# A change to a kernel

A Trainium2 kernel in raw Bass. Each change is traced through the code before it is run; then its result is given, and at the end why.

## The inputs

From the reference program:

~~~python
D_MODEL = 1024
BATCH = 1
SEQ = 1024
DEPTH = 2
CHUNK = 64
N_EVEN = (DEPTH + 1) // 2
N_ODD = DEPTH // 2
RMS_EPS = 1e-6
RWKV_WIDTH = D_MODEL // 2
RWKV_HEAD_DIM = 64
RWKV_HEADS = RWKV_WIDTH // RWKV_HEAD_DIM
RWKV_DECAY_RANK = 64
RWKV_A_RANK = 64
RWKV_GATE_RANK = 128
RWKV_COLS = 3 * RWKV_WIDTH + RWKV_DECAY_RANK + RWKV_A_RANK + RWKV_GATE_RANK
RWKV_GN_EPS = 64e-5
LRU_WIDTH = D_MODEL // 2
LRU_BLOCKS = 8
LRU_BLOCK_DIM = LRU_WIDTH // LRU_BLOCKS
CONV_WIDTH = 4
LRU_C = 8.0
LRU_COLS = 2 * LRU_WIDTH
AB_COLS = RWKV_COLS + LRU_COLS
AB_MIX_WIDTH = RWKV_WIDTH + LRU_WIDTH
HGRN_WIDTH = D_MODEL
HGRN_EXPAND = 128
HGRN_HEADS = HGRN_WIDTH // HGRN_EXPAND
HGRN_COLS = 4 * HGRN_WIDTH
N_GROUPS = 4
EXPERTS_PER_GROUP = 8
N_EXPERTS = N_GROUPS * EXPERTS_PER_GROUP
TOP_K = 2
EXPERT_FF = 512
ROUTE_BLOCK = 128
kernel_name = "hybrid_rwkv7_rglru_hgrn2_hmoe"
~~~

The reference program's inputs, by name, type and shape:

~~~text
x: float32 [1, 1024, 1024]
norm_mix: float32 [2, 1024]
norm_ffn: float32 [2, 1024]
norm_final: float32 [1024]
ab_w_in: float32 [1, 1024, 2816]
rw_mu: float32 [1, 1792]
rw_w0: float32 [1, 512]
rw_w2: float32 [1, 64, 512]
rw_a0: float32 [1, 512]
rw_a2: float32 [1, 64, 512]
rw_g2: float32 [1, 128, 512]
rw_k_k: float32 [1, 512]
rw_k_a: float32 [1, 512]
rw_r_k: float32 [1, 8, 64]
rw_ln_w: float32 [1, 512]
rw_ln_b: float32 [1, 512]
lru_conv_w: float32 [1, 4, 512]
lru_conv_b: float32 [1, 512]
lru_w_a: float32 [1, 8, 64, 64]
lru_b_a: float32 [1, 512]
lru_w_x: float32 [1, 8, 64, 64]
lru_b_x: float32 [1, 512]
lru_lambda: float32 [1, 512]
ab_w_out: float32 [1, 1024, 1024]
c_w_in: float32 [1, 1024, 4096]
c_lower_bound: float32 [2, 1024]
c_norm_w: float32 [1, 1024]
c_w_out: float32 [1, 1024, 1024]
moe_w_group: float32 [2, 1024, 4]
moe_b_group: float32 [2, 4]
moe_w_expert: float32 [2, 1024, 32]
moe_b_expert: float32 [2, 32]
moe_w_gate: float32 [2, 32, 1024, 512]
moe_w_up: float32 [2, 32, 1024, 512]
moe_w_down: float32 [2, 32, 512, 1024]
~~~

## The kernel

This version passes the check below. Parts that the changes do not touch are left out, as marked.

~~~python
from contextlib import ExitStack, contextmanager
import concourse.bass as bass
from concourse import mybir
F32 = mybir.dt.float32
F32R = mybir.dt.float32r
I32 = mybir.dt.int32
U32 = mybir.dt.uint32
ALU = mybir.AluOpType
ACT = mybir.ActivationFunctionType
AX = mybir.AxisListType
P = 128
D = 1024
S = 1024
KT = D // P
TT = S // P
HALF = 512
# ... lines 17 to 23 left out
AB_TILES = AB_COLS // P
# ... lines 25 to 34 left out
def take(eng, sem, n=1):
    eng.wait_ge(sem, n)
    eng.sem_inc(sem, -n)
class Chain:
    def __init__(self, eng, sem):
        self.eng, self.sem, self.n = eng, sem, 0
# ... lines 41 to 45 left out
def phase(nc, c):
    with ExitStack() as ctx:
        held, sems, tag = ExitStack(), [], nc.next_id()
        def sem(name, by_pool_dma=False):
            if by_pool_dma:
                return c.ctx.enter_context(nc.semaphore(f"{name}_{tag}"))
            s = held.enter_context(nc.semaphore(f"{name}_{tag}"))
            sems.append(s)
            return s
        def sb(name, shape, dt=F32):
            return ctx.enter_context(nc.sbuf_tensor(f"{name}_{tag}", shape, dt))
# ... lines 57 to 70 left out
def mix_in(nc, c, a, proj, h_T, h_low, b):
# ... lines 72 to 78 left out
    SLOT = [T_XB, T_XB + 1, T_WA, T_GATE, T_GATE + 1, T_XB + 2, T_XB + 3, T_GATE + 2, T_GATE + 3,
# ... lines 80 to 87 left out
    with phase(nc, c) as (sem, sb):
# ... lines 89 to 101 left out
        kk_done, kk_squared, kk_summed, kk_max, kk_log, kk_root, mod_done, k_modded, b4_done, b3_done, b2_done, b4_used, done = (
# ... lines 103 to 122 left out
        ps = c.ps
# ... lines 124 to 127 left out
        with nc.Block() as block:
# ... lines 129 to 194 left out
            def _(pe):
                def turn(t):
                    pe.wait_ge(hn_ready, t + 1)
                    if t >= 2:
                        pe.wait_ge(h_low_done, t - 1)
                    for q in range(KT):
                        last = pe.transpose(ps[:, 4 + 2 * (t % 2) + q // 4, (q % 4) * P:(q % 4 + 1) * P], hn[:, t, q * P:(q + 1) * P],
                                            c.ident[:])
                    last.then_inc(turned, 1)
# ... lines 204 to 281 left out
            def _(act):
# ... lines 283 to 288 left out
                def high(t):
                    act.wait_ge(turned, t + 1)
                    bk = 4 + 2 * (t % 2)
                    act.copy(h_T[:, :, t * P:(t + 1) * P], ps[:, bk:bk + 2, :].rearrange("p b (k n) -> p (b k) n", k=4)).then_inc(h_high_done, 1)
                def weight_high(i):
# ... lines 294 to 296 left out
                    act.copy(wh[:, i % 2], wt[:]).then_inc(w_high, 1)
                def evac(i):
                    act.wait_ge(summed, i + 1)
                    into, src = proj[:, SLOT[i], :], flat(ps[:, bank(i):bank(i) + 2, :])
# ... lines 301 to 307 left out
                    if i >= V0:
                        act.wait_ge(done, i - V0 + 1)
                    if i in mixed_by:
                        act.activation(into, src, ACT.Identity, scale=mu_1[:, COLS[i]:COLS[i] + 1]).then_inc(copied, 1)
                    else:
                        act.copy(into, src).then_inc(copied, 1)
# ... lines 314 to 433 left out
                act.activation(flat(b.step[:]), flat(tmp[:]), ACT.Exp, scale=-RATE).then_inc(g_done, 1)
            @block.vector
            def _(dve):
                ch = Chain(dve, order)
                def mean_square(t):
                    dve.wait_ge(squared, t + 1)
                    dve.tensor_scalar(var[:, t:t + 1], ss[:, t:t + 1], 1.0 / D, EPS, ALU.mult, ALU.add).then_inc(var_ready, 1)
# ... lines 441 to 445 left out
                def low(t):
                    dve.wait_ge(h_high_done, t + 1)
                    bk, tok = 4 + 2 * (t % 2), slice(t * P, (t + 1) * P)
                    dve.tensor_tensor(h_low[:, :, tok], ps[:, bk:bk + 2, :].rearrange("p b (k n) -> p (b k) n", k=4),
                                      h_T[:, :, tok].bitcast(F32), ALU.subtract).then_inc(h_low_done, 1)
                def weight_low(i):
                    dve.wait_ge(w_high, i + 1)
                    dve.tensor_tensor(wl[:, i % 2], wt[:], wh[:, i % 2].bitcast(F32), ALU.subtract).then_inc(w_low, 1)
                def shift(i):
                    dve.wait_ge(copied, i + 1)
                    into, src = proj[:, SLOT[i], 1:S], flat(ps[:, bank(i):bank(i) + 2, :])[:, 0:S - 1]
# ... lines 457 to 505 left out
                def decay_sums(js):
# ... lines 507 to 517 left out
                    for j in js:
                        ch(dve.tensor_tensor(chunked(B2[j]), chunked(B2[j]), bcast(mid[:, j, :], 2, HD), ALU.subtract))
                        dve.tensor_tensor(ab[:, j, :], B2[j], ab[:, j, :], ALU.subtract).then_inc(first_ready, 1)
# ... lines 521 to 527 left out
                def key_parts(js):
                    for j in js:
                        dve.wait_ge(kk_root, j + 1)
                        ch(dve.tensor_tensor(kk[:, j, :], kk[:, j, :], B4[j], ALU.mult))
                        dve.sem_inc(kk_done_v, 1)
# ... lines 533 to 539 left out
                def queries(j):
                    dve.wait_ge(mixed, mixed_by[R0 + j])
                    dve.wait_ge(b2_done, j + 1)
                    dve.tensor_tensor(r[:, j, :], r[:, j, :], B2[j], ALU.mult).then_inc(done, 1)
# ... lines 544 to 588 left out
def rwkv_chunks(nc, c, a, proj, b):
# ... lines 590 to 596 left out
    with phase(nc, c) as (sem, sb):
# ... lines 598 to 611 left out
        early = c.w_out_rows[:].rearrange("p k n -> p (k n)")
# ... lines 613 to 631 left out
        ps = c.ps
# ... lines 633 to 637 left out
        ROWS = ((k, 2, 2), (v, 0, 0), (bb, 1, 1))
# ... lines 639 to 646 left out
        with nc.Block() as block:
# ... lines 648 to 658 left out
            def _(pe):
# ... lines 660 to 692 left out
                def rows(f, m):
                    src, bk, _ = ROWS[m]
# ... lines 695 to 867 left out
            def _(act):
                def tok_out(f, m):
                    act.wait_ge(rows_done, 3 * f + m + 1)
                    act.copy(tok[:, f % 3, ROWS[m][2]].rearrange("p i n -> p (i n)"), ps[:, ROWS[m][1], :]).then_inc(tok_ready, 1)
                def gram_out(f, ci):
# ... lines 873 to 875 left out
                    act.copy(LT[:, f % 2, ci * NPAIR:(ci + 1) * NPAIR].rearrange("p i m n -> p (i m n)"), ps[:, ci, :]).then_inc(lt_out, 1)
                def low_copy(f):
# ... lines 878 to 880 left out
                    act.copy(LW[:].rearrange("p i n -> p (i n)"), ps[:, 2, :]).then_inc(low_out, 1)
                def gram_k_out(f):
# ... lines 883 to 885 left out
                    act.copy(MT[:, f % 2].rearrange("p i m n -> p (i m n)"), ps[:, 0:2, :].rearrange("p b n -> p (b n)")).then_inc(mt_out, 1)
                def t1_out(f, lv):
                    act.wait_ge(t1_done, NLV * f + lv + 1)
                    act.copy(T1[:].rearrange("p i n -> p (i n)"), ps[:, 3, :]).then_inc(t1_copied, 1)
                def u_out(f, ci):
                    act.wait_ge(u_done, 2 * f + ci + 1)
                    act.copy(U[:, ci].rearrange("p j n -> p (j n)"), o_u).then_inc(u_copied, 1)
                def sa_out(f, ci):
                    act.wait_ge(sa_done, 2 * f + ci + 1)
                    act.copy(SA[:, ci].rearrange("p j n -> p (j n)"), o_sa).then_inc(sa_copied, 1)
                def y_out(f, ci):
                    act.wait_ge(y_done, 2 * f + ci + 1)
                    act.copy(y[:, :, chunk(f, ci)], o_y.rearrange("p (j n) -> p j n", j=NPAIR)).then_inc(y_copied, 1)
# ... lines 899 to 969 left out
            def _(dve):
# ... lines 971 to 1062 left out
                    if seq:
                        state(f - 1, 1)
# ... lines 1065 to 1071 stand in the diff
    NL = NG + NE
    GU, DN = FF * KT // D, FF // P
    NPC = 2 * GU + DN
    KP = KT // GU
    FAR = 8192.0
    with phase(nc, c) as (sem, sb):
# ... lines 1078 to 1082 left out
        wo_high, wo_low, y_high, y_low, y_used, projected, added = (
            sem(n) for n in ("wo_high", "wo_low", "y_high", "y_low", "y_used", "projected", "added"))
# ... lines 1085 to 1098 left out
        ps = c.ps
# ... lines 1100 to 1118 left out
        lay([f32("w_raw", NPC, D)],
            [f32("raw_first", 2 * GU, D), f32("hn", 2, D), f32("h_T", 2, KT, P)])
        lay([f32r("x_high", 2, KT, P), f32r("x_low", 2, KT, P)],
            [f32("at_pos", 2 * TT, P), f32("reach", 2 * TT, NBLK + 1), f32("at_block", 2 * TT, NBLK)],
            [f32("next_rows", 2, D), f32("next_gain", D), *(f32(n, TT) for n in ("next_sums", "next_var", "next_std", "next_rstd"))])
        lay([f32("hidden", FF), f32r("hidden_high", DN, P), f32r("hidden_low", DN, P)],
            [f32("w_router", KT, NL), f32("b_router", NL), f32("tokens_before", P), f32("iota", P), f32("iota_128", EPG),
             f32("block_bounds", NBLK + 1), f32("expert_rows_at", NE), f32("restart", NE, TT), f32("place", 2, TT),
             *(f32(n, TT) for n in ("square_sums", "var", "std", "rstd")), f32("logits", TT, NL),
             *(f32(n, TT) for n in ("gmax", "gsum", "ggate", "m1", "m2", "rden", "first")),
             *(f32(n, TT, NG) for n in ("g_shift", "g_sel", "g_tmp"))])
        lay([f32("y_rows", D)], [f32("gain_rows", D)])
        xg = sb("x_rows", [P, D])[:]
# ... lines 1132 to 1134 left out
        idx = sb("row_index", [P, 2], I32)
        raw, wh, wl, xh, xl = (at[n] for n in ("w_raw", "w_high", "w_low", "x_high", "x_low"))
# ... lines 1137 to 1142 stand in the diff
        ss, var, std, rstd, lg = (at[n] for n in ("square_sums", "var", "std", "rstd", "logits"))
        col = {n: at[n] for n in ("gmax", "gsum", "ggate", "m1", "m2", "rden", "first")}
# ... lines 1145 to 1151 left out
        hn2, gb2, ss2, var2, std2, rstd2 = (at[n] for n in ("next_rows", "next_gain", "next_sums", "next_var", "next_std", "next_rstd"))
# ... lines 1153 to 1159 left out
        with nc.Block() as block:
            @block.sync
            def _(sp):
                def expert(b):
                    return sp.value_load(block_expert[0:1, bass.ds(b, 1)], min_val=0, max_val=NE - 1)
                def split_done():
                    take(sp, low_made)
                    sp.sem_inc(w_ready, 1)
                def load(e, pieces, fresh=False):
                    for p in pieces:
                        if not fresh:
                            split_done()
                        w, k0, kn = (w_down, p - 2 * GU, 1) if p >= 2 * GU else ((w_gate, w_up)[p // GU], p % GU * KP, KP)
# ... lines 1173 to 1179 stand in the diff
                sp.dma_start(gb, gain.partition_broadcast(P)).then_inc(gain_in, 16)
                sp.dma_start(wr[:, :, 0:NG], a["moe_w_group"][layer].rearrange("(k p) g -> p k g", p=P)).then_inc(par_in, 16)
                sp.dma_start(wr[:, :, NG:NL], a["moe_w_expert"][layer].rearrange("(k p) g -> p k g", p=P)).then_inc(par_in, 16)
                sp.dma_start(bias[:, 0:NG], a["moe_b_group"][layer].partition_broadcast(P)).then_inc(par_in, 16)
                sp.dma_start(bias[:, NG:NL], a["moe_b_expert"][layer].partition_broadcast(P)).then_inc(par_in, 16)
# ... lines 1185 to 1191 stand in the diff
                    sp.wait_ge(rows_in[q], 16 * TT // 2)
                load(slice(0, 1), down_p, fresh=True)
# ... lines 1194 to 1206 left out
                for i in range(2 * TT):
# ... lines 1208 to 1211 left out
                    if i == 1:
                        sp.dma_start(gb2, next_gain.partition_broadcast(P)).then_inc(next_in, 16)
                for t in range(TT):
# ... lines 1215 to 1217 left out
                    else:
                        sp.wait_ge(combined, t + 1)
                        sp.dma_start(c.res_rows[t * P:(t + 1) * P, :], c.res[:, t, :]).then_inc(kept, 16)
# ... lines 1221 to 1226 left out
            def _(pool):
# ... lines 1228 to 1251 left out
                def gathered(arrival, landed):
                    pool.wait_ge(arrival, landed)
                    pool.sem_inc(x_ready, 1)
# ... lines 1255 to 1260 left out
                def scattered(arrival, landed):
                    pool.wait_ge(arrival, landed)
                    pool.sem_inc(y_free, 1)
# ... lines 1264 to 1277 left out
                pool.sem_inc(y_all, 1)
            @block.scalar
            def _(act):
                def y_part(t):
                    if t >= 2:
                        act.wait_ge(y_used, t - 1)
                    act.copy(xh[:, t % 2], y[:, :, t * P:(t + 1) * P]).then_inc(y_high, 1)
# ... lines 1285 to 1293 left out
                def turned_out(t):
# ... lines 1295 to 1297 left out
                    act.copy(h_T[:, t % 2, 0:4, :], ps[:, B_TR, :].rearrange("p (k n) -> p k n", k=4)).then_inc(copied_a, 1)
                def high(pieces, fresh=False):
                    for p in pieces:
# ... lines 1301 to 1303 left out
                        act.copy(wh[:, p, :], raw[:, p, :]).then_inc(high_made, 1)
                def x_high(q):
                    take(act, x_turned)
                    act.sem_inc(x_free, 1)
                    act.copy(xh[:, q], ps[:, B_X:B_X + 2, :].rearrange("p b (k n) -> p (b k) n", k=4)).then_inc(order_a, 1)
                    take(act, order_a)
                    act.sem_inc(xh_made, 1)
                    act.sem_inc(xh_ready, 1)
# ... lines 1312 to 1314 left out
                def hidden_high():
                    take(act, hid_turned)
                    act.copy(hh.rearrange("p k n -> p (k n)"), ps[:, B_H, :]).then_inc(order_a, 1)
                    take(act, order_a)
                    act.sem_inc(hh_made, 1)
                    act.sem_inc(hh_ready, 1)
                def y_out():
                    take(act, d_done)
                    take(act, y_free)
                    act.copy(yb.rearrange("p (b n) -> p b n", b=2), ps[:, B_Y:B_Y + 2, :]).then_inc(y_ready, 1)
                def step(q, first=False, last=False):
                    if not last:
                        high(range(0, 2))
                        x_high(1 - q)
                        high(range(2, GU))
                    silu()
                    if last:
                        take(act, w_free, 2 * GU)
                    else:
                        high(range(GU, 2 * GU))
                    high(down_p, fresh=first)
                    if not first:
                        y_out()
                    hidden_high()
# ... lines 1339 to 1349 left out
                def next_high(t):
                    act.wait_ge(next_turned, t + 1)
# ... lines 1352 to 1358 stand in the diff
                        take(act, raw_in[k], 16)
                    act.copy(wo_h[:, k, :], w_rows[:, k, :]).then_inc(wo_high, 1)
# ... lines 1361 to 1369 left out
                act.sem_inc(x_free, 1)
                act.sem_inc(y_free, 1)
# ... lines 1372 to 1378 left out
                step(0, first=True)
                with act.Fori(1, n):
                    step(1)
                    step(0)
                step(1, last=True)
# ... lines 1384 to 1392 left out
            def _(pe):
                def project(t, h):
                    if h == 0:
                        pe.wait_ge(y_low, t + 1)
                    if t >= 2:
                        pe.wait_ge(added, 2 * (t - 2) + h + 1)
# ... lines 1399 to 1405 stand in the diff
                            n += 1
                    ins.then_inc(projected, 1)
                def next_turn(t):
# ... lines 1409 to 1411 left out
                    for k in range(KT):
                        last = pe.transpose(ps[:, 2 * (t % 2) + k // 4, (k % 4) * P:(k % 4 + 1) * P], hn2[:, t % 2, k * P:(k + 1) * P],
                                            c.ident[:])
                    last.then_inc(next_turned, 1)
                def turn_rows(t):
# ... lines 1417 to 1420 left out
                    for h in range(2):
                        for k in range(4):
                            last = pe.transpose(ps[:, B_TR + h, k * P:(k + 1) * P],
                                                hn[:, t % 2, (4 * h + k) * P:(4 * h + k + 1) * P], c.ident[:])
# ... lines 1425 to 1474 left out
                def step(q, first=False, last=False):
                    take(pe, xh_ready)
                    take(pe, xl_ready)
                    gate_or_up(B_G, 0, q)
                    if not last:
                        turn_x(before=g_done)
                    gate_or_up(B_U, GU, q, before=g_done if last else None)
                    if first:
                        pe.drain().then_inc(u_done, 1)
                    else:
                        down(before=u_done)
                    turn_hidden(before=None if first else d_done)
                for t in range(TT):
# ... lines 1488 to 1491 left out
                    pe.sem_inc(y_used, 1)
# ... lines 1493 to 1524 left out
            def _(dve):
                ch = Chain(dve, order)
                def mean_square(t):
                    dve.wait_ge(squared, t + 1)
                    dve.tensor_scalar(var[:, t:t + 1], ss[:, t:t + 1], 1.0 / D, EPS, ALU.mult, ALU.add).then_inc(var_ready, 1)
                def y_rest(t):
# ... lines 1531 to 1533 left out
                    dve.tensor_tensor(xl[:, t % 2], y[:, :, t * P:(t + 1) * P], xh[:, t % 2].bitcast(F32), ALU.subtract).then_inc(y_low, 1)
# ... lines 1535 to 1545 left out
                def turned_out(t):
# ... lines 1547 to 1549 left out
                    dve.tensor_copy(h_T[:, t % 2, 4:8, :], ps[:, B_TR + 1, :].rearrange("p (k n) -> p k n", k=4)).then_inc(copied_v, 1)
# ... lines 1551 to 1555 left out
                    ch(dve.tensor_reduce(col["first"], hot, AX.X, ALU.min))
                    ch(dve.tensor_tensor(hot, hot, bcast(col["first"], 2, n), ALU.is_equal))
                def low(pieces):
                    for p in pieces:
                        take(dve, high_made)
                        dve.tensor_tensor(wl[:, p, :], raw[:, p, :], wh[:, p, :].bitcast(F32), ALU.subtract).then_inc(low_made, 1)
                def x_low(q):
                    take(dve, xh_made)
                    dve.tensor_tensor(xl[:, q], ps[:, B_X:B_X + 2, :].rearrange("p b (k n) -> p (b k) n", k=4),
                                      xh[:, q].bitcast(F32), ALU.subtract).then_inc(xl_ready, 1)
# ... lines 1566 to 1569 left out
                def hidden_low():
                    take(dve, hh_made)
                    dve.tensor_tensor(hl.rearrange("p k n -> p (k n)"), ps[:, B_H, :],
                                      hh.rearrange("p k n -> p (k n)").bitcast(F32), ALU.subtract).then_inc(hl_ready, 1)
                def step(q, last=False):
                    if not last:
                        low(range(0, 2))
                        x_low(1 - q)
                        low(range(2, 2 * GU))
                    hidden()
# ... lines 1580 to 1586 stand in the diff
                dve.wait_ge(gain_in, 16)
                for t in range(TT):
# ... lines 1589 to 1602 left out
                dve.tensor_tensor(gsh, g, bcast(col["gmax"], 2, NG), ALU.subtract).then_inc(group_shift, 1)
# ... lines 1604 to 1613 left out
                dve.tensor_tensor(col["m2"], col["m2"], col["m1"], ALU.subtract).then_inc(pair_shift, 1)
# ... lines 1615 to 1672 left out
                def combine(t):
# ... lines 1674 to 1682 left out
                    dve.sem_inc(combined, 1)
                def next_mean(t):
                    dve.wait_ge(next_squared, t + 1)
                    dve.tensor_scalar(var2[:, t:t + 1], ss2[:, t:t + 1], 1.0 / D, EPS, ALU.mult, ALU.add).then_inc(next_var, 1)
# ... lines 1687 to 1691 left out
                def next_low(t):
                    dve.wait_ge(high_done, t + 1)
                    b, tok = 2 * (t % 2), slice(t * P, (t + 1) * P)
                    dve.tensor_tensor(h_low[:, :, tok], ps[:, b:b + 2, :].rearrange("p b (k n) -> p (b k) n", k=4),
                                      h_high[:, :, tok].bitcast(F32), ALU.subtract).then_inc(low_done, 1)
                combine(0)
                dve.wait_ge(next_in, 16)
                for t in range(TT):
# ... lines 1700 to 1702 left out
                    if t and not last_norm:
                        next_low(t - 1)
# ... lines 1705 to 1711 stand in the diff
        names = ("par_in", "lb_order", "lb_exp", "masks_made", "order", "order_a",
                 "proj_done", "fq_ready", "v_ready", "g_ready", "head_done", "fg_ready", "lf_ready", "k_ready",
                 "diff_ready", "exp_ready", "level_ready", "step_ready", "kd_ready", "qe_ready", "bc_ready",
                 "v_turned", "v_rows_ready", "kd_turned", "kd_rows_ready", "ds_done", "s_ready", "score_ready",
                 "o_done", "sq_ready", "sq_summed", "var_ready", "rstd_ready", "tail_free", "o_read")
        s = {n: sem(n) for n in names}
# ... lines 1718 to 1725 stand in the diff
        KD, QE = sb("k_to_end", [P, S]), sb("q_from_start", [P, S])
        VR, KR = sb("v_rows", [P, TT, P]), sb("k_rows", [P, TT, P])
# ... lines 1728 to 1732 left out
        lb, lb1, nw = sb("lower_bound", [P, HEADS]), sb("one_minus_lb", [P, HEADS]), sb("norm_w", [P, HEADS])
        l0, l1, lm = (sb(n, [P, HEADS]) for n in ("lb0", "lb1_in", "lb_max"))
        ps = c.ps
# ... lines 1736 to 1755 left out
        with nc.Block() as block:
# ... lines 1757 to 1761 left out
            def _(sp):
                ORDER = (1, 0, 2, 3)
                sp.dma_start(wt[:], w_t[:, :, ORDER[0] * D:ORDER[0] * D + P]).then_inc(w_in, 16)
                for t, v in ((l0, lower_bound[0]), (l1, lower_bound[1]), (nw, norm_w)):
                    sp.dma_start(t[:], column(v)).then_inc(s["par_in"], 16)
                for m in range(1, 4):
                    take(sp, low_made)
                    sp.sem_inc(w_ready, 1)
                    sp.dma_start(wt[:], w_t[:, :, ORDER[m] * D:ORDER[m] * D + P]).then_inc(w_in, 16)
                with sp.Fori(1, HEADS) as h:
                    for m in range(4):
                        take(sp, low_made)
                        sp.sem_inc(w_ready, 1)
                        c0 = ORDER[m] * D
                        sp.dma_start(wt[:], w_t[:, :, bass.ds(h * P + c0, P)]).then_inc(w_in, 16)
# ... lines 1777 to 1782 stand in the diff
                    for m in range(4):
                        take(pe, w_ready)
                        take(pe, bank_free[m % 2])
                        for h in range(NH):
                            tok = slice(h * HALF, (h + 1) * HALF)
                            parts = [(wx, hx, k) for k in range(KT) for wx, hx in ((wh, h_T), (wh, h_low), (wl, h_T))]
# ... lines 1789 to 1801 left out
                def level_gram(lv):
# ... lines 1803 to 1807 left out
                    for n in range(TT):
# ... lines 1809 to 1813 left out
                        else:
                            for i in range(4):
                                at, m4 = n * P + 32 * i, m // 4
# ... lines 1817 to 1833 stand in the diff
                    gram(K[:], Q[:, par, :])
                    for lv in range(NL):
                        project(4)
                        take(pe, s["level_ready"])
                        level_gram(lv)
                    project(4)
                    take(pe, s["v_rows_ready"])
                    take(pe, s["kd_ready"])
                    turn(KD[:], s["kd_turned"])
                    project(8)
                    take(pe, s["kd_rows_ready"])
                    for n in range(TT):
                        last = pe.matmul(ps[:, 6 + n // 4, (n % 4) * P:(n % 4 + 1) * P], KR[:, n, :], VR[:, n, :], start=True, stop=True)
                    last.then_inc(s["ds_done"], 1)
                    project(8)
                    take(pe, s["s_ready"])
                    take(pe, s["qe_ready"])
                    for b in range(2):
                        take(pe, gram_free[b])
                    for n in range(TT):
                        o = ps[:, 4 + n // 4, (n % 4) * P:(n % 4 + 1) * P]
                        pe.matmul(o, VR[:, n, :], SC[:, n, :], start=True, stop=False)
                        last = pe.matmul(o, ST[:, n, :], QE[:, n * P:(n + 1) * P], start=False, stop=True)
                    last.then_inc(s["o_done"], 1)
                    project(8)
                    take(pe, s["sq_ready"])
                    for h in range(NH):
                        last = pe.matmul(ps[:, 6 + h, :], c.ones[:], KD[:, h * HALF:(h + 1) * HALF], start=True, stop=True)
# ... lines 1862 to 1875 stand in the diff
                for q in range(2):
                    act.sem_inc(bank_free[q], 1)
# ... lines 1878 to 1880 left out
                def high(m):
                    take(act, w_in, 16)
                    act.copy(wh[:, m % 2], wt[:]).then_inc(high_made, 1)
                def copy_out(m, par):
                    take(act, s["proj_done"])
                    src = pair(ps[:, 2 * (m % 2):2 * (m % 2) + 2, :])
                    if m == 0:
                        link(act.activation(F[:, par, :], src, ACT.Sigmoid))
                    elif m == 2:
                        link(act.copy(V[:, par, :], src))
                    else:
                        link(act.activation((Q if m == 1 else G)[:, par, :], src, ACT.Silu))
                    act.sem_inc(bank_free[m % 2], 1)
                    act.sem_inc(s[("fq_ready", "fq_ready", "v_ready", "g_ready")[m]], 1)
# ... lines 1895 to 1899 left out
                def log_f(par):
                    take(act, s["fg_ready"])
                    act.activation(F[:, par, :], F[:, par, :], ACT.Ln).then_inc(s["lf_ready"], 1)
# ... lines 1903 to 1905 left out
                    level_exp(0)
                    level_exp(1)
# ... lines 1908 to 1930 stand in the diff
                        copy_out(2, 1 - par)
# ... lines 1932 to 1939 stand in the diff
                    link(act.activation(F[:, par, :], F[:, par, :], ACT.Ln))
                    act.activation(F[:, par, :], F[:, par, :], ACT.Exp, scale=-0.5).then_inc(s["rstd_ready"], 1)
                    if more:
                        copy_out(3, 1 - par)
                        if ahead:
                            high(1)
                        v_rows()
# ... lines 1947 to 1957 left out
                with act.Fori(0, HEADS // 2 - 1):
                    step(0, True)
# ... lines 1960 to 1963 left out
            def _(dve):
# ... lines 1965 to 1967 left out
                def low(m):
                    take(dve, high_made)
                    dve.tensor_tensor(wl[:, m % 2], wt[:], wh[:, m % 2].bitcast(F32), ALU.subtract).then_inc(low_made, 1)
# ... lines 1971 to 1983 left out
                for b in range(2):
                    dve.sem_inc(gram_free[b], 1)
                dve.sem_inc(s["tail_free"], 1)
                dve.sem_inc(s["head_done"], 1)
                link(dve.memset(ST[:, 0, :], 0.0))
                link(dve.memset(SC[:], 0.0))
                def pick_diagonal():
                    for b in range(2):
# ... lines 1992 to 1994 left out
                        dve.sem_inc(gram_free[b], 1)
# ... lines 1996 to 2003 left out
                def picked(lv, n=1):
                    take(dve, s["order"], n)
                    dve.sem_inc(gram_free[lv % 2], 1)
                def diff(lv):
                    v, hw = level_view(BC[:], lv), HLEVELS[lv]
                    ref = v[:, :, hw - 1:hw].to_broadcast([P, S // (2 * hw), 2 * hw])
                    dve.tensor_tensor(level_view(E[:, lv % 4, :], lv), v, ref, ALU.subtract).then_inc(s["diff_ready"], 1)
                def scale(lv, par, behind=None):
                    take(dve, s["exp_ready"])
                    v, hw = level_view(E[:, lv % 4, :], lv), HLEVELS[lv]
                    kv, qv = level_view(K[:], lv), level_view(Q[:, par, :], lv)
                    dve.tensor_tensor(v[:, :, 0:hw], v[:, :, 0:hw], kv[:, :, 0:hw], ALU.mult).then_inc(s["order"], 1)
                    if behind is None:
# ... lines 2017 to 2020 left out
                def front(h, par):
                    take(dve, s["fq_ready"], 2)
                    link(dve.tensor_scalar(F[:, par, :], F[:, par, :], col(lb1, h), col(lb, h), ALU.mult, ALU.add))
                    link(dve.tensor_scalar(K[:], F[:, par, :], -1.0, 1.0, ALU.mult, ALU.add))
                    dve.sem_inc(s["fg_ready"], 1)
                    dve.sem_inc(s["k_ready"], 1)
                    take(dve, s["lf_ready"])
                    link(dve.tensor_tensor_scan(BC[:], reset[:], F[:, par, :], 0.0, ALU.mult, ALU.add))
# ... lines 2029 to 2034 stand in the diff
                    diff(3)
                    for lv in range(2, NL):
                        pick(lv - 2)
                        scale(lv, par, behind=lv - 2)
                        if more and lv == 5:
# ... lines 2040 to 2042 left out
                        if lv + 2 == NL:
                            bc = BC[:].rearrange("p (n q) -> p n q", q=P)
                            dve.tensor_tensor(KD[:].rearrange("p (n q) -> p n q", q=P), bc[:, :, P - 1:P].to_broadcast([P, TT, P]), bc,
                                              ALU.subtract).then_inc(s["diff_ready"], 1)
# ... lines 2047 to 2049 left out
                    picked(NL - 2)
                    pick(NL - 1)
# ... lines 2052 to 2057 stand in the diff
                        link(dve.scalar_tensor_tensor(out=ST[:, n + 1, :], in0=ST[:, n, :], scalar=step_decay[:, n:n + 1],
                                                      in1=ps[:, 6 + n // 4, (n % 4) * P:(n % 4 + 1) * P], op0=ALU.mult, op1=ALU.add))
                    dve.sem_inc(s["s_ready"], 1)
                    if more:
                        low(3)
# ... lines 2063 to 2068 stand in the diff
                    dve.sem_inc(s["tail_free"], 1)
                    if more:
                        scale(0, 1 - par)
                        scale(1, 1 - par)
                    take(dve, s["rstd_ready"])
                    link(dve.scalar_tensor_tensor(out=F[:, par, :], in0=pair(ps[:, 4:6, :]), scalar=col(nw, h), in1=F[:, par, :],
                                                  op0=ALU.mult, op1=ALU.mult))
                    for b in range(2):
                        dve.sem_inc(gram_free[b], 1)
                    take(dve, s["g_ready"])
                    link(dve.tensor_tensor(y_T[:, bass.ds(h, 1), :], F[:, par:par + 1, :], G[:, par:par + 1, :], ALU.mult))
                    dve.sem_inc(s["head_done"], 1)
                    if more and ahead:
# ... lines 2082 to 2094 left out
def trunk(nc, a, out):
    c = Chip()
    with ExitStack() as ctx:
        def sb(name, shape, dt=F32):
            return ctx.enter_context(nc.sbuf_tensor(name, shape, dt))
# ... lines 2100 to 2104 left out
        c.res_rows = nc.dram_tensor("residual_rows", [S, D], F32).ap()
        c.ident = sb("ident", [P, P])
        c.ones = sb("ones", [P, P])
        c.ps = ctx.enter_context(nc.psum_tensor("ps", [P, 8, HALF], F32))
        c.rows = nc.dram_tensor("h_rows", [S, D], F32).ap()
        c.ys = nc.dram_tensor("expert_rows", [2 * S, D], F32).ap()
        c.w_out_in = [ctx.enter_context(nc.semaphore(f"w_out_in{k}")) for k in range(KT)]
        with nc.sbuf_tensor("below_w_out", [P, 3 * KT, D], F32), nc.sbuf_tensor("w_out_rows", [P, KT, D], F32) as c.w_out_rows:
            pass
        with nc.sbuf_tensor("proj", [P, AB_TILES, S], F32) as proj, nc.sbuf_tensor("head_ones", [P, P], F32) as c.head_ones, ExitStack() as mix:
            def mb(name, shape):
                return mix.enter_context(nc.sbuf_tensor(name, shape, F32))
# ... lines 2117 to 2119 left out
            b.step = mb("step", [P, NPAIR, NCH])
# ... lines 2121 to 2124 left out
            with nc.sbuf_tensor("h_high", [P, KT, S], F32R) as h_T, nc.sbuf_tensor("h_low", [P, KT, S], F32R) as h_low:
                mix_in(nc, c, a, proj, h_T, h_low, b)
            rwkv_chunks(nc, c, a, proj, b)
        with ExitStack() as later:
            y_T = later.enter_context(nc.sbuf_tensor("y_T", [P, KT, S], F32))
# ... lines 2130 to 2137 stand in the diff
                clear_used(pool, c)
        c.used_before.close()
_INS = ["x", "norm_mix", "norm_ffn", "norm_final", "ab_w_in", "rw_mu", "rw_w0", "rw_w2", "rw_a0", "rw_a2", "rw_g2",
        "rw_k_k", "rw_k_a", "rw_r_k", "rw_ln_w", "rw_ln_b", "lru_conv_w", "lru_conv_b", "lru_w_a", "lru_b_a",
        "lru_w_x", "lru_b_x", "lru_lambda", "ab_w_out", "c_w_in", "c_lower_bound", "c_norm_w", "c_w_out",
        "moe_w_group", "moe_b_group", "moe_w_expert", "moe_b_expert", "moe_w_gate", "moe_w_up", "moe_w_down"]
def kernel(**inputs):
# ... lines 2145 to 2149 left out
    for name in _INS:
        v = np.ascontiguousarray(inputs[name])
        if name == "x":
            v = v.reshape(S, D)
        arrays["in_" + name] = v
        aps[name] = nc.dram_tensor("in_" + name, v.shape, mybir.dt.from_np(v.dtype), kind="ExternalInput").ap()
    out = nc.dram_tensor("out_y", [S, D], F32, kind="ExternalOutput").ap()
# ... lines 2157 to 2160 left out
~~~

## The check

Each version is built for the chip and then run in the instruction-level simulator with its race detector on. The run must end, and the outputs must be finite and agree with the reference within bounds. A version can fail by a data race, a semaphore race, a deadlock, NaN or inf, wrong values, a read of memory that it has not written, or a refusal by the build. The simulator fills memory that was never written with NaN and refuses most reads of bytes that still belong to an earlier tile.

## Change 1, to the kernel above

~~~diff
--- before.py
+++ after.py
@@ -1065,7 +1065,7 @@
                 state(NTURN - 1, 0)
                 for u in range(len(units)):
                     finish(u)
-def moe(nc, c, a, layer, y, w_out, next_gain, fetch=None, early=False, h_high=None, h_low=None, out=None):
+def moe(nc, c, a, layer, y, w_out, next_gain, fetch=None, early=False, split=None, h_high=None, h_low=None, out=None):
     gain = a["norm_ffn"][layer]
     last_norm = h_high is None
     w_gate, w_up, w_down = a["moe_w_gate"][layer], a["moe_w_up"][layer], a["moe_w_down"][layer]
@@ -1137,6 +1137,8 @@
         hid, hh, hl, yb = (at[n] for n in ("hidden", "hidden_high", "hidden_low", "y_rows"))
         wo_h, wo_l, hn, h_T, gb = (at[n] for n in ("wo_high", "wo_low", "hn", "h_T", "gain_rows"))
         w_rows = c.w_out_rows if early else raw
+        if split is not None:
+            wo_h, wo_l = split
         at_pos, reach, at_blk = at["at_pos"], at["reach"], at["at_block"]
         wr, bias, upper, it = (at[n] for n in ("w_router", "b_router", "tokens_before", "iota"))
         i128, bounds, e_rows, restart, place = (at[n] for n in ("iota_128", "block_bounds", "expert_rows_at", "restart", "place"))
@@ -1173,7 +1175,7 @@
                         src = w[e if isinstance(e, slice) else bass.ds(e, 1), k0 * P:(k0 + kn) * P].rearrange("e (p k) f -> p (e k) f", k=kn)
                         sp.dma_start(raw[:, p, :].rearrange("p (k f) -> p k f", k=kn), src).then_inc(raw_in[p], 16)
                 for k in range(KT):
-                    if not early:
+                    if not early and split is None:
                         sp.dma_start(raw[:, k, :], w_out[k * P:(k + 1) * P, :]).then_inc(raw_in[k], 16)
                     if fetch is not None:
                         sp.dma_start(c.res[:, k, :], fetch[k * P:(k + 1) * P, :]).then_inc(res_in[k], 16)
@@ -1185,7 +1187,8 @@
                 for t in range(TT):
                     sp.wait_ge(hn_ready, t + 1)
                     sp.dma_start(c.rows[t * P:(t + 1) * P, :], hn[:, t % 2, :]).then_inc(rows_in[t % 2], 16)
-                    sp.wait_ge(wo_low, t + 1)
+                    if split is None:
+                        sp.wait_ge(wo_low, t + 1)
                     load(slice(0, 1), [t], fresh=True)
                 sp.wait_ge(summed, TT)
                 for q in range(2):
@@ -1352,7 +1355,7 @@
                     b = 2 * (t % 2)
                     act.copy(h_high[:, :, t * P:(t + 1) * P], ps[:, b:b + 2, :].rearrange("p b (k n) -> p (b k) n", k=4)).then_inc(high_done, 1)
                 y_part(0)
-                for k in range(KT):
+                for k in range(KT if split is None else 0):
                     if early:
                         act.wait_ge(c.w_out_in[k], 16)
                     else:
@@ -1399,7 +1402,7 @@
                     n = 0
                     for ys, wp, ready in ((xh, wo_h, wo_high), (xl, wo_h, None), (xh, wo_l, wo_low)):
                         for k in range(KT):
-                            if t == 0 and h == 0 and ready is not None:
+                            if t == 0 and h == 0 and ready is not None and split is None:
                                 pe.wait_ge(ready, k + 1)
                             ins = pe.matmul(ps[:, B_P + 2 * (t % 2) + h, :], ys[:, t % 2, k, :], wp[:, k, h * HALF:(h + 1) * HALF],
                                             start=n == 0, stop=n == 3 * KT - 1)
@@ -1580,7 +1583,7 @@
                     low(down_p)
                     hidden_low()
                 y_rest(0)
-                for k in range(KT):
+                for k in range(KT if split is None else 0):
                     dve.wait_ge(wo_high, k + 1)
                     dve.tensor_tensor(wo_l[:, k, :], w_rows[:, k, :], wo_h[:, k, :].bitcast(F32), ALU.subtract).then_inc(wo_low, 1)
                 y_rest(1)
@@ -1705,7 +1708,7 @@
                     next_rows(t)
                 if not last_norm:
                     next_low(TT - 1)
-def hgrn(nc, c, w, lower_bound, norm_w, h_T, h_low, y_T):
+def hgrn(nc, c, w, lower_bound, norm_w, h_T, h_low, y_T, w_out):
     w_t = w.rearrange("(k p) m -> p k m", p=P)
     NL = len(HLEVELS)
     with phase(nc, c) as (sem, sb):
@@ -1718,8 +1721,13 @@
         w_in, high_made, low_made, w_ready = sem("w_in"), sem("high_made"), sem("low_made"), sem("w_ready")
         bank_free = [sem("bank_free0"), sem("bank_free1")]
         gram_done, gram_free = [sem("gram_done0"), sem("gram_done1")], [sem("gram_free0"), sem("gram_free1")]
+        RING = 5
+        with nc.sbuf_tensor("w_out_ring", [P, RING, D], F32) as ring:
+            pass
         wt = sb("w_tiles", [P, KT, P])
         wh, wl = sb("w_high", [P, 2, KT, P], F32R), sb("w_low", [P, 2, KT, P], F32R)
+        w_dead, out_high, out_low = sem("w_dead"), sem("out_high"), sem("out_low")
+        out_in = [sem(f"out_in{k}") for k in range(KT)]
         Q, G, V, F = c.head_rows
         K, BC = sb("k", [P, S]), sb("cum_log_f", [P, S])
         E = sb("level_ops", [P, 4, S])
@@ -1777,6 +1785,11 @@
                 take(sp, low_made)
                 sp.sem_inc(w_ready, 1)
                 sp.wait_ge(s["par_in"], 48)
+                sp.wait_ge(w_dead, 1)
+                for k in range(KT):
+                    if k >= RING:
+                        sp.wait_ge(out_low, k - RING + 1)
+                    sp.dma_start(ring[:, k % RING, :], w_out[k * P:(k + 1) * P, :]).then_inc(out_in[k], 16)
             @block.tensor
             def _(pe):
                 def projection():
@@ -1817,17 +1830,23 @@
                                 last = pe.matmul(ps[32 * i:32 * i + 32, 4 + b, n * HD + 16 * i:n * HD + 16 * (i + 1)],
                                                  e[:, at:at + 32], later[:, n * m + i * m4:n * m + (i + 1) * m4, :], start=True, stop=True)
                     last.then_inc(gram_done[b], 1)
-                def turn(src, done):
+                def turn(src, done, first=None):
                     for n in range(TT):
                         last = pe.transpose(ps[:, 6 + n // 4, (n % 4) * P:(n % 4 + 1) * P], src[:, n * P:(n + 1) * P], c.ident[:])
+                        if n == 0 and first is not None:
+                            last.then_inc(first, 1)
                     last.then_inc(done, 1)
-                def turn_v(par):
+                def turn_v(par, first=None):
                     take(pe, s["v_ready"])
                     take(pe, s["tail_free"])
-                    turn(V[:, par, :], s["v_turned"])
-                def step(par, more):
+                    turn(V[:, par, :], s["v_turned"], first)
+                def step(par, more, final=False):
                     ahead = projection() if more else iter(())
+                    if not more:
+                        take(pe, bank_free[0])
                     def project(n):
+                        if not more:
+                            pe.matmul(ps[:, 0, :], c.ident[:], Q[:, par, 0:HALF], start=True, stop=True)
                         for _ in range(3 * n):
                             next(ahead, None)
                     take(pe, s["k_ready"])
@@ -1862,14 +1881,14 @@
                     last.then_inc(s["sq_summed"], 1)
                     project(9)
                     if more:
-                        turn_v(1 - par)
+                        turn_v(1 - par, w_dead if final else None)
                 for _ in projection():
                     pass
                 turn_v(0)
                 with pe.Fori(0, HEADS // 2 - 1):
                     step(0, True)
                     step(1, True)
-                step(0, True)
+                step(0, True, final=True)
                 step(1, False)
             @block.scalar
             def _(act):
@@ -1908,23 +1927,35 @@
                 def v_rows():
                     take(act, s["v_turned"])
                     act.copy(VR[:].rearrange("p t n -> p (t n)"), pair(ps[:, 6:8, :])).then_inc(s["v_rows_ready"], 1)
+                def row_high(*ks):
+                    for k in ks:
+                        act.wait_ge(out_in[k], 16)
+                        act.copy(h_T[:, k, :], ring[:, k % RING, :]).then_inc(out_high, 1)
                 def step(par, more, ahead=True):
                     level_exp(2)
                     level_exp(3)
                     level_exp(4)
+                    if not more:
+                        row_high(0)
                     level_exp(5)
+                    if not more:
+                        row_high(1)
                     if more:
                         take(act, s["head_done"])
                         copy_out(0, 1 - par)
                         high(2)
                     for lv in range(6, NL):
                         level_exp(lv)
+                    if not more:
+                        row_high(2)
                     take(act, s["diff_ready"])
                     act.activation(KD[:], KD[:], ACT.Exp).then_inc(s["exp_ready"], 1)
                     act.activation(QE[:], BC[:], ACT.Exp).then_inc(s["exp_ready"], 1)
                     if more:
                         copy_out(1, 1 - par)
                         high(3)
+                    if not more:
+                        row_high(3, 4)
                     take(act, s["kd_turned"])
                     act.copy(KR[:].rearrange("p t n -> p (t n)"), pair(ps[:, 6:8, :])).then_inc(s["kd_rows_ready"], 1)
                     if more:
@@ -1932,8 +1963,12 @@
                         log_f(1 - par)
                         if ahead:
                             high(0)
+                    if not more:
+                        row_high(5, 6)
                     take(act, s["o_done"])
                     act.activation(KD[:], pair(ps[:, 4:6, :]), ACT.Square).then_inc(s["sq_ready"], 1)
+                    if not more:
+                        row_high(7)
                     if more:
                         first_exps()
                     take(act, s["var_ready"])
@@ -2029,6 +2064,10 @@
                     dve.sem_inc(s["bc_ready"], 1)
                     diff(0)
                     diff(1)
+                def row_low(*ks):
+                    for k in ks:
+                        dve.wait_ge(out_high, k + 1)
+                        dve.tensor_tensor(h_low[:, k, :], ring[:, k % RING, :], h_T[:, k, :].bitcast(F32), ALU.subtract).then_inc(out_low, 1)
                 def step(h, par, more, ahead=True):
                     pick_diagonal()
                     diff(2)
@@ -2052,6 +2091,8 @@
                     picked(NL - 1)
                     take(dve, s["exp_ready"])
                     dve.tensor_tensor(QE[:], QE[:], Q[:, par, :], ALU.mult).then_inc(s["qe_ready"], 1)
+                    if not more:
+                        row_low(0, 1)
                     take(dve, s["ds_done"])
                     take(dve, s["step_ready"])
                     for n in range(TT - 1):
@@ -2063,6 +2104,8 @@
                         front(h + 1, 1 - par)
                         if ahead:
                             low(0)
+                    if not more:
+                        row_low(*range(2, KT))
                     take(dve, s["sq_summed"])
                     link(dve.tensor_scalar(F[:, par, :], pair(ps[:, 6:8, :]), 1.0 / P, EPS, ALU.mult, ALU.add))
                     dve.sem_inc(s["var_ready"], 1)
@@ -2130,8 +2173,8 @@
             h_T, h_low = (later.enter_context(nc.sbuf_tensor(n, [P, KT, S], F32R)) for n in ("h_high_1", "h_low_1"))
         moe(nc, c, a, 0, proj[:, 0:KT, :], a["ab_w_out"][0], a["norm_mix"][1], fetch=a["x"], early=True, h_high=h_T, h_low=h_low)
         with nc.sbuf_tensor("hgrn_y_h", [P, 3 * KT, S], F32):
-            hgrn(nc, c, a["c_w_in"][0], a["c_lower_bound"], a["c_norm_w"][0], h_T, h_low, y_T)
-        moe(nc, c, a, 1, y_T[:], a["c_w_out"][0], a["norm_final"], fetch=c.res_rows, out=out)
+            hgrn(nc, c, a["c_w_in"][0], a["c_lower_bound"], a["c_norm_w"][0], h_T, h_low, y_T, a["c_w_out"][0])
+        moe(nc, c, a, 1, y_T[:], a["c_w_out"][0], a["norm_final"], fetch=c.res_rows, split=(h_T, h_low), out=out)
         with nc.Block() as block:
             @block.gpsimd
             def _(pool):
~~~

### Trace

1. The diff in order.
   - `moe` gains `split=None`.
   - `wo_h, wo_l = split` replaces the two laid-out buffers.
   - SP in `moe` skips the `w_out` load into `raw[:, k, :]` and skips `wait_ge(wo_low, t + 1)`.
   - ACT and DVE skip their eight-row split loops, and PE skips its waits on `wo_high` and `wo_low`.
   - `hgrn` gains `w_out`, a five-row `ring`, and semaphores `w_dead`, `out_high`, `out_low` and eight `out_in`.
   - SP in `hgrn` loads eight rows into the ring.
   - PE increments `w_dead` at the first transpose of the last `turn_v`. In the last head it takes `bank_free[0]` and issues extra matmuls into bank 0.
   - ACT gets `row_high` (ring to `h_T`) and DVE gets `row_low` (ring minus `h_T` to `h_low`).
   - `trunk` passes `a["c_w_out"][0]` to `hgrn` and `split=(h_T, h_low)` to the second `moe`.

2. Ring address. `ring` is opened and closed at once, then `wt`, `wh` and `wl` are allocated. Sizes per partition: `ring` 5 x 1024 x 4 = 20480 bytes; `wt` 4096, `wh` 8192, `wl` 8192, together 20480. Under stack placement, row 0 lies on `wt`, rows 1 and 2 on `wh`, rows 3 and 4 on `wl`, with no spill into later tensors. `c.w_out_rows` is likewise used after its scope closes. Are the old bytes dead when the DMA lands? Step 3 tests that.

3. `w_dead`. Trips: `Fori(0, 3)` runs six steps, then `step(0, True, final=True)`, then `step(1, False)`, making eight heads. The final step calls `turn_v(1 - par, w_dead)` after its last `project(9)`, and `if n == 0 ...: last.then_inc(first, 1)` sits on the first transpose. Has the last projection been fully issued by then?
   - A projection is 4 x 2 x 24 = 192 matmuls.
   - Printed calls are `project(4)` per level, then 4, 8, 8, 8, 9. `range(6, NL)` and the level code suggest seven levels, giving 28 + 37 = 65, times 3 = 195 pulls.
   - The yield line is left out. The earlier code needs head 7 projected before `step(1, False)` anyway, and these are its last pulls.

   The Trainium skill states that matmuls start and complete in program order, so completion of that transpose follows every projection read of `wh`, `wl`, `h_T` and `h_low`. `wt` was last read by ACT's `high` and DVE's `low`; SP's final `take(sp, low_made)` comes before `sp.wait_ge(w_dead, 1)`, and `low` itself follows `high_made`. All three old buffers are dead.

4. Ring reuse. For k = 0 to 4 there is no slot wait. k = 5 waits `out_low >= 1`, k = 6 waits 2, k = 7 waits 3. Row 0's `row_low` follows `out_high >= 1`, so both readers of slot 0 are finished before row 5 lands; slots 1 and 2 go the same way. Each row has its own `out_in[k]` at 16, so no two DMAs share a count. `out_high` is incremented only by ACT and `out_low` only by DVE, both strict FIFO queues, and DVE waits `k + 1` for row k. No semaphore race appears.

5. Does `h_T` get overwritten while needed? ACT waits `out_in[k]`, whose DMA follows `w_dead`, so PE has finished with it. `h_low` is written after `out_high`, further down the same chain. With head 7 projected, no later projection exists.

6. Can the waits form a cycle in `step(1, False)`?
   - ACT's `v_rows()` in the previous step takes `v_turned`, which follows `w_dead`. So the ring DMAs are released before ACT enters the last step.
   - `row_high(0)` to `row_high(4)` need only DMAs.
   - `row_high(5, 6)` needs `out_low` 1 and 2, from `row_low(0, 1)`. That sits before DVE's `take(dve, s["ds_done"])` and after the `qe_ready` multiply, whose `exp_ready` ACT has already produced. It needs `out_high >= 2`, already issued.
   - ACT makes `kd_rows_ready` before `row_high(5, 6)`, so PE reaches `ds_done`; DVE builds the states and signals `s_ready` before `row_low(2..7)`.
   - `row_high(7)` needs `out_low >= 3`, from row 2, whose high half came earlier. PE's `o_done` needs `s_ready` and `qe_ready`, both made before the long `row_low`.
   - `row_low` of row 7 waits for `row_high(7)`, which follows `sq_ready`; only after it does DVE take `sq_summed` and give `var_ready`, and ACT waits for `var_ready` after `row_high(7)`.

   Every edge points backwards, so no deadlock.

7. The extra matmul: `pe.matmul(ps[:, 0, :], c.ident[:], Q[:, par, 0:HALF], start=True, stop=True)`.
   - Legality: 512 columns is one bank, and both operands are SBUF. `ident` is F32, and `Q` already serves as the operand beside F32 `K` in `gram`.
   - Data: the first call follows `take(pe, s["k_ready"])`, which follows DVE's `take(dve, s["fq_ready"], 2)`, so Silu has written `Q[:, 1]`. Afterwards `Q` is only read.
   - Bank 0: is `bank_free[0]` met too soon? Increments are one initial plus two per head, 17 in all; projections take 16. At `take(pe, bank_free[0])` only the seventeenth can satisfy it, and it comes after `copy_out` for m = 2 of head 7 has passed `link`. Banks 0 and 1 have no later reader in the printed `hgrn` code. `copy_out(3)` reads banks 2 and 3.

   No collision.

8. The second `moe`: are `h_T` and `h_low` intact when `project` reads them? Both were allocated in `later`, whose block closes before the `moe` calls, so placement matters. `y_T`, `h_T` and `h_low` are consecutive at 32 KiB each: offsets 0, 32, 64 KiB. `below_w_out` is 96 KiB, so `w_out_rows` starts at 96. `moe` uses `w_rows = c.w_out_rows if early else raw` and guards `raw[:, t]` by `wo_low` even when early, which fits `raw` beginning at 96 with `w_high` and `w_low` as 48 + 48 KiB below it. Then `y`, `wo_high`, `wo_low` fit at 0, 32, 64, exactly where `y_T`, `h_T` and `h_low` lie. The `lay` lines that would prove this are left out. Printed overlays put `hn` and the local `h_T` above `raw_first`, away from rows 0 to 7.

9. Removed waits in `moe`.
   - `raw_in[k]` loses both its `w_out` increment and ACT's `take(act, raw_in[k], 16)`, so later counts agree.
   - SP now loads `raw[:, t]` after `hn_ready` only; this `moe` loads no `w_out` data there, so `wo_low` has nothing to guard.
   - PE's waits on `wo_high` and `wo_low` have no producer and are gated too. `project` still waits `y_low`.
   - The final `row_low` results cross the end of the `hgrn` block; the phase's own `y_T` depends on the same boundary.
   - Values: `c_w_out[0]` rows of 128 by 1024 fill `[:, k, :]`, the same split as before.

10. Resources. The ring adds no live SBUF, and `hgrn` gains 11 semaphores over about 43, against the 256 on the core, of which some are reserved. The F32 to F32R copies match those in the old split loop.

11. Weighing. No printed line gives a fault. The riskiest access is the ring DMA over `wt`, `wh` and `wl`, closed by `sp.wait_ge(w_dead, 1)` after `take(sp, low_made)`. The residual doubt is the unseen `lay` placement, where an overlap would give a refused read or a race; the printed sizes point to exact coincidence. The forecast is a pass.

Verdict before the run: it passes the check (chance of passing: 86 in 100).

### Result

The version passed the check. It also gave the right result on a Trainium2 chip.

## Why change 1 passed

A near version failed with a data race:

~~~text
RaceCondition: Single-core race (core 0)
WRITE(w_out_ring) without proper synchronization with prior op READ(w_high_10444) which is PE instruction #11425, but this WRITE is only synchronized with PE instructions through #11423. The current op is SDMA packets on HWDGE queue of SP (qSPDynamicHW) engines 0,1,2,3,4,5,6,7,8,9,10,11,12,13,14,15 (#526 on engine 0).
Prior Instruction I-12244 :  PE Matmult out=[dt.float32@ps_set+512:[[4096, 128], [1, 512]]] in=[dt.float32r@h_low_1_set+512:[[8192, 128], [1, 512]], dt.float32r@w_high_10444_set:[[2048, 128], [1, 128]]] start_tensor_calc=False stop_tensor_calc=False tile_size=(128, 128) tile_position=(0, 0) 
[cut]
~~~

From that version to this one:

~~~diff
--- before.py
+++ after.py
@@ -1831,13 +1831,15 @@
                                                  e[:, at:at + 32], later[:, n * m + i * m4:n * m + (i + 1) * m4, :], start=True, stop=True)
                     last.then_inc(gram_done[b], 1)
-                def turn(src, done):
+                def turn(src, done, first=None):
                     for n in range(TT):
                         last = pe.transpose(ps[:, 6 + n // 4, (n % 4) * P:(n % 4 + 1) * P], src[:, n * P:(n + 1) * P], c.ident[:])
+                        if n == 0 and first is not None:
+                            last.then_inc(first, 1)
                     last.then_inc(done, 1)
-                def turn_v(par):
+                def turn_v(par, first=None):
                     take(pe, s["v_ready"])
                     take(pe, s["tail_free"])
-                    turn(V[:, par, :], s["v_turned"])
-                def step(par, more, last=False):
+                    turn(V[:, par, :], s["v_turned"], first)
+                def step(par, more, final=False):
                     ahead = projection() if more else iter(())
                     if not more:
@@ -1879,8 +1881,6 @@
                     last.then_inc(s["sq_summed"], 1)
                     project(9)
-                    if last:
-                        pe.sem_inc(w_dead, 1)
                     if more:
-                        turn_v(1 - par)
+                        turn_v(1 - par, w_dead if final else None)
                 for _ in projection():
                     pass
@@ -1889,5 +1889,5 @@
                     step(0, True)
                     step(1, True)
-                step(0, True, last=True)
+                step(0, True, final=True)
                 step(1, False)
             @block.scalar
~~~

The riskiest access is the ring DMA. `w_out_ring` is opened and closed at once, so its five rows share bytes with `wt`, `wh` and `wl`; the last projection's matmuls still read `wh` and `wl`. The deciding order is `last.then_inc(first, 1)` on the first transpose of the final `turn_v`, awaited by `sp.wait_ge(w_dead, 1)`.

The Trainium skill gives the rule: an increment on an engine instruction fires at its completion, and TensorE matmuls complete in program order. That transpose stands behind every projection matmul.

The near version ran `pe.sem_inc(w_dead, 1)` after `project(9)`. That is a sequencer instruction; the PSUM page says such an increment waits only for earlier instructions to be dispatched. The message shows a ring write against a `w_high` read at PE instruction #11425, with synchronization only through #11423. The read goes to bank 1, so by `2 * (m % 2)` and `h` it belongs to an even m, not the last one; in the near version `step` rebinds `last` to a matmul, so `if last:` ran the increment in every step and the first head's increment already met `sp.wait_ge(w_dead, 1)`.

Rows 5 to 7 are held by `sp.wait_ge(out_low, k - RING + 1)`. The writes of `h_T` and `h_low` follow `out_in[k]` and so the same transpose.

The trace in hindsight. Step 3 decided it: the increment sits on a transpose, and matmuls complete in order. It did not contrast this with a bare `sem_inc`, one fault of the near version.

One count is false. Step 10 says "over about 43"; the printed `names` hold 35, and the ten named beside them make 45. The version was built and passed, so nothing changes.

Step 2 assumed stack placement; the near message confirms that the ring overlaps `w_high`. Step 3 inferred seven levels and the pull count with the yield line left out. Step 8 guessed the `lay` offsets, and step 7 relied on the unprinted `link`. The passing check and the right chip result settle that these doubts caused no failure here, without confirming the exact offsets.

To carry over. When a DMA reuses bytes that matmuls read and waits for TensorE's own increment, check that this increment is attached to a matmul or transpose behind the last reader, or to a drain, since a separate `sem_inc` on the queue, with no covering wait or drain before it, does not signal that the matmuls have completed.
